# A change to a kernel

A Trainium2 kernel in raw Bass. Each change is traced through the code before it is run; then its result is given, and at the end why.

## The inputs

From the reference program:

~~~python
D_MODEL = 1024
BATCH = 1
SEQ = 512
DEPTH = 1
CHUNK = 64
Q_BLOCK = 128
ROPE_THETA = 500000.0
EPS = 1e-6
NEG = -1e30
MLA_HEADS = 8
MLA_Q_LORA = 384
MLA_KV_LORA = 256
MLA_NOPE = 64
MLA_ROPE = 32
MLA_V = 64
DSA_HEADS = 8
DSA_HEAD_DIM = 64
DSA_ROT = DSA_HEAD_DIM // 4
IDX_HEADS = 8
IDX_DIM = 64
IDX_ROT = IDX_DIM // 4
DSA_TOPK_MAX = 256
N_GROUPS = 8
EXPERTS_PER_GROUP = 4
N_EXPERTS = N_GROUPS * EXPERTS_PER_GROUP
EXPERT_FF = 256
TOPK_IN_GROUP = 2
IN_SIZES = (
    MLA_Q_LORA,
    MLA_KV_LORA,
    MLA_ROPE,
    DSA_HEADS * DSA_HEAD_DIM,
    DSA_HEADS * DSA_HEAD_DIM,
    DSA_HEADS * DSA_HEAD_DIM,
    IDX_HEADS * IDX_DIM,
    IDX_DIM,
    IDX_HEADS,
    D_MODEL,
    D_MODEL,
)
IN_WIDTH = sum(IN_SIZES)
MEM_LEN = 256
HEAD_DIM = 64
SB_HEADS = 8
SB_WIDTH = SB_HEADS * HEAD_DIM
DIL_CONFIG = ((128, 1), (512, 4), (2048, 16))
N_DIL_GROUPS = 3
DIL_HEADS_PER_GROUP = 4
DIL_HEADS = N_DIL_GROUPS * DIL_HEADS_PER_GROUP
DIL_WIDTH = DIL_HEADS * HEAD_DIM
def setup_inputs(seed=0):
    out = dict(first_inputs(seed))
    for name, value in second_inputs(seed + 1).items():
        if name != "x":
            out[name + "_2"] = value
    return out
def setup_inputs(seed=0):
    import zlib
    import numpy as np
    out = dict(_drawn_inputs(seed))
    spreads = {}
    factors = {'mla_q_norm_g': 4.127,
     'mla_kv_norm_g': 3.608,
     'b_router_group': 4.617,
     'b_router_expert': 5.729,
     'g_mix_2': 5.387,
     'g_mem_2': 8.0,
     'g_q_dil_2': 8.0,
     'g_k_dil_2': 8.0,
     'g_q_mem_2': 8.0,
     'g_k_mem_2': 8.0,
     'b_gate_2': 8.0,
     'g_ffn_2': 41.086}
    for name, (base, spread) in spreads.items():
        noise = np.random.default_rng([zlib.crc32(name.encode()), seed]).standard_normal(out[name].shape)
        drawn = base * np.exp(spread * noise) if base else spread * noise
        out[name] = __import__('jax').numpy.asarray(drawn.astype(out[name].dtype))
    for name, factor in factors.items():
        out[name] = (out[name] * factor).astype(out[name].dtype)
    return out
~~~

## The kernel

This version passes the check below. Parts that the changes do not touch are left out, as marked.

~~~python
from contextlib import ExitStack
import numpy as np
import concourse.bass as bass
from concourse import mybir
F32 = mybir.dt.float32
F32R = mybir.dt.float32r
U32 = mybir.dt.uint32
I32 = mybir.dt.int32
ALU = mybir.AluOpType
ACT = mybir.ActivationFunctionType
AX = mybir.AxisListType
EPS = 1e-6
# ... lines 13 to 135 left out
    def up(self, by):
        self.value += by
        return self.sem, by
# ... lines 139 to 145 left out
def r(a):
    return a.bitcast(F32R)
def span(k, w=128):
    return slice(w * k, w * k + w)
def program(nc, d, out, sizes):
    ctx = ExitStack()
    with ctx:
# ... lines 153 to 173 left out
        def sems(names, new=False):
            return [sem(n, new) for n in names.split()]
        bank = [ctx.enter_context(nc.psum_tensor(f"bank{k}", [128, 512], F32))[:, :] for k in range(8)]
# ... lines 177 to 184 left out
        in_x, in_c, in_g = sems("in_x in_c in_g")
        n_sq, n_var, n_root, n_rows, n_turn, n_keptA, n_keptV = sems("n_sq n_var n_root n_rows n_turn n_keptA n_keptV")
        cw = ctx.enter_context(ExitStack())
        HT, HTl = sb2("HT", [128, 8, 512], cw)
        NS = 3
        W2 = [sb2(f"W{k}", [128, 4096], cw) for k in range(NS)]
        w_in = [sem(f"w_in{k}") for k in range(NS)]
# ... lines 192 to 194 left out
        FREE = {}
        def w_src(n):
            return d["weights"][int(offs[n]):int(offs[n + 1])].rearrange("(p f) -> p f", p=128)
        def load_weights(e, upto):
            for n in range(loaded[0], upto):
                if n >= NS:
                    e.wait_ge(*FREE[n - NS])
                e.dma_start(W2[n % NS][0][:, 0:sizes[n]], w_src(n)).then_inc(*w_in[n % NS].up(16))
            loaded[0] = max(loaded[0], upto)
        def wait_weight(e, n):
            e.wait_ge(*w_in[n % NS](16 * (n // NS) + 16))
        def weight(n):
            return W2[n % NS][0][:, 0:sizes[n]]
# ... lines 208 to 213 left out
        def act_inverse_root(e, o, v):
            k = as_(e.activation(o, v, ACT.Ln))
            e.wait_ge(as_.sem, k)
            return e.activation(o, o, ACT.Exp, scale=-0.5)
# ... lines 218 to 232 left out
        class Norm:
            def __init__(self, c, tag, use, turn, dst, gain, rows=None):
                self.use, self.turn, self.dst, self.gain = use, turn, dst, gg(gain)
# ... lines 236 to 250 left out
            def pe_turn(self, e):
                for k in range(8):
# ... lines 253 to 256 left out
                    i.then_inc(*n_turn.up(1))
            def act_keep(self, e):
                for k in range(0, 8, 2):
                    e.wait_ge(*n_turn(8 * self.turn + k + 1))
                    e.activation(self.dst[:, k, :], bank[k], ACT.Copy, scale=self.gain[:, k:k + 1]).then_inc(*n_keptA.up(1))
            def dve_keep(self, e):
                for k in range(1, 8, 2):
                    e.wait_ge(*n_turn(8 * self.turn + k + 1))
                    e.tensor_scalar(self.dst[:, k, :], bank[k], self.gain[:, k:k + 1], None, ALU.mult).then_inc(*n_keptV.up(1))
            def wait(self, e):
                e.wait_ge(*n_keptA(4 * self.turn))
                e.wait_ge(*n_keptV(4 * self.turn))
# ... lines 269 to 273 left out
        ht = lambda k, tb: HT[:, k, span(tb)]
# ... lines 275 to 286 left out
        class Attention:
            def __init__(self, c, tag, banks, blocks, heads, q, k, v, keys, bias, scale, width, P, PT, ON, oT):
                self.banks, self.heads, self.q, self.k, self.v, self.keys = banks, heads, q, k, v, keys
                self.bias, self.scale, self.width, self.P, self.PT, self.ON, self.oT = bias, scale, width, P, PT, ON, oT
# ... lines 291 to 293 left out
                (self.scored, self.reduced, self.powered, self.turned, self.keptA, self.keptV, self.valued,
                 self.normed, self.flipped, self.stored) = sems(" ".join(
# ... lines 296 to 337 left out
            def dve(self, e, step):
# ... lines 339 to 360 left out
                if 0 <= n < self.n:
# ... lines 362 to 364 left out
                    if self.bias:
                        if n >= len(self.P):
                            e.wait_ge(*self.turned(n - len(self.P) + 1))
                        e.tensor_tensor_reduce(self.P[n % len(self.P)][:, 0:kn], self.banks[0][:, 0:kn], self.bias(i, h), -self.scale, 3e38,
                                               ALU.add, ALU.min, self.NM[:, n:n + 1]).then_inc(*self.reduced.up(1))
                    else:
                        k = vs(e.tensor_reduce(self.MX[:, n:n + 1], self.banks[0][:, 0:kn], AX.X, ALU.max))
                        e.wait_ge(vs.sem, k)
                        e.tensor_scalar(self.NM[:, n:n + 1], self.MX[:, n:n + 1], -self.scale, None, ALU.mult).then_inc(*self.reduced.up(1))
            def act(self, e, step):
# ... lines 375 to 389 left out
                if 0 <= n < self.n:
# ... lines 391 to 396 left out
                    e.activation(p, p if self.bias else self.banks[0][:, 0:kn], ACT.Exp, bias=self.NM[:, n:n + 1],
                                 scale=-1.0 if self.bias else self.scale, accum_out=self.RS[:, n:n + 1]).then_inc(*self.powered.up(1))
# ... lines 399 to 403 left out
        with ExitStack() as c0:
# ... lines 405 to 408 left out
            with ExitStack() as c1:
                norm = Norm(c1, "mix", 0, 0, None, "mix")
                t_hi, t_lo = sems("t_hi t_lo")
                with nc.Block() as block:
# ... lines 413 to 419 left out
                    def _(e):
# ... lines 421 to 425 left out
                        for k in range(8):
                            e.wait_ge(*n_turn(k + 1))
                            e.activation(r(HTh[:, k, :]), bank[k], ACT.Copy, scale=norm.gain[:, k:k + 1]).then_inc(*t_hi.up(1))
                    @block.vector
                    def _(e):
# ... lines 431 to 433 left out
                        for k in range(8):
                            e.wait_ge(*t_hi(k + 1))
                            e.scalar_tensor_tensor(r(HTl[:, k, :]), bank[k], norm.gain[:, k:k + 1], HTh[:, k, :], ALU.mult, ALU.subtract).then_inc(*t_lo.up(1))
# ... lines 437 to 440 left out
            with ExitStack() as c1:
# ... lines 442 to 450 left out
                RH = [nc.alloc_sbuf_tensor_at(f"RH{n}", [128, 4096], F32, offset=at)[:, :] for n, at in enumerate((kaT_at, qaT_at))]
# ... lines 452 to 461 left out
                r_prod, r_out, r_sq, r_var, r_root, r_work, r_turn, r_keep = sems("r_prod r_out r_sq r_var r_root r_work r_turn r_keep")
                i_logit, i_relu, i_sum = sems("i_logit i_relu i_sum")
                q_hi, q_lo = sems("q_hi q_lo")
# ... lines 465 to 473 left out
                def quarter(t, j):
                    c = slice(2 * j * WIDTH[t], (2 * j + 2) * WIDTH[t])
                    return weight(t)[:, c], RH[t % 2][:, c], W2[t % NS][1][:, c]
                def act_quarter(e, t, j):
                    raw, hi, lo = quarter(t, j)
# ... lines 479 to 482 left out
                    e.activation(r(hi), raw, ACT.Copy).then_inc(*q_hi.up(1))
                def dve_quarter(e, t, j):
                    raw, hi, lo = quarter(t, j)
                    e.wait_ge(*q_hi(4 * t + j + 1))
                    e.tensor_tensor(r(lo), raw, hi, ALU.subtract).then_inc(*q_lo.up(1))
# ... lines 488 to 491 left out
                def index_units(step):
                    lo, hi = (upto(s) + 2 if upto(s) else 0 for s in (step - 1, step))
                    return [u for u in range(24) if lo <= place(u) < hi]
# ... lines 495 to 501 left out
                def act_relu(e, u):
# ... lines 503 to 506 left out
                    e.activation(RL[u % 2][:, 0:128 * i + 128], bank[6 + u % 2][:, 0:128 * i + 128], ACT.Relu, scale=0.125).then_inc(*i_relu.up(1))
# ... lines 508 to 533 left out
                for t in range(10):
                    FREE[t] = r_prod(4 * t + 4)
                with nc.Block() as block:
# ... lines 537 to 540 left out
                    def _(e):
                        for step in range(45):
                            n = step
                            if n < 40:
# ... lines 545 to 551 left out
                                w, nw = weight(t), WIDTH[t]
                                bk = bank[n % 2][:, 0:nw]
                                if t < 6:
                                    hi, lo = RH[t % 2], W2[t % NS][1]
                                    for k in range(8):
# ... lines 557 to 559 left out
                                        e.matmul(bk, r(HTl[:, k, a]), r(hi[:, c]), start=k == 0, stop=False)
                                        e.matmul(bk, r(HTh[:, k, a]), r(lo[:, c]), start=False, stop=False)
                                        i = e.matmul(bk, r(HTh[:, k, a]), r(hi[:, c]), start=False, stop=k == 7)
# ... lines 563 to 589 left out
                    def _(e):
                        for j in range(4):
                            act_quarter(e, 0, j)
                        for step in range(45):
# ... lines 594 to 616 left out
                            if n in at:
# ... lines 618 to 622 left out
                                if t == 0:
                                    for j in range(3):
                                        e.activation(cqT[:, j, span(tb)], b0[:, span(j)], ACT.Copy, scale=gg("cq")[:, j:j + 1])
                                    e.activation(kiT[:, span(tb)], b0[:, 384:512], ACT.Copy).then_inc(*r_keep.up(1))
                                elif t == 5:
                                    e.activation(ckvT[:, 0, span(tb)], b0[:, 0:128], ACT.Copy, scale=gg("ckv")[:, 0:1])
                                    e.activation(ckvT[:, 1, span(tb)], b0[:, 128:256], ACT.Copy, scale=gg("ckv")[:, 1:2]).then_inc(*r_keep.up(1))
# ... lines 630 to 720 left out
            class Gates:
                def __init__(self, c, tag, tiles, out_tiles, branches, width, bias, split=False):
# ... lines 723 to 731 left out
                    (self.h_hi, self.h_lo, self.w_hi, self.w_lo, self.gated, self.sig, self.projected, self.mul, self.y_sum, self.y_hi, self.y_lo,
                     self.x_mm, self.x_add, self.p_hi, self.p_lo, self.o_hi, self.o_lo) = sems(" ".join(n + tag for n in (
                         "h_hi", "h_lo", "w_hi", "w_lo", "gated", "sig", "projected", "mul", "y_sum", "y_hi", "y_lo", "x_mm", "x_add", "p_hi", "p_lo", "o_hi", "o_lo")))
                    for m in range(8):
                        for t in {tiles(m), branches[0][2](m)[0]}:
                            FREE[t] = self.projected(nb * m + nb)
                    for n in range(2):
                        FREE[out_tiles[n]] = self.x_mm(4 * n + 4)
                def parts(self, n):
                    t = self.tiles(n) if n < 8 else self.out_tiles[n - 8]
                    w = 8 * self.width if n < 8 else 4096
                    return t, w, self.WH[n % 2][:, 0:w], W2[t % NS][1][:, 0:w]
                def branch_part(self, n):
                    t = self.tiles(n)
                    c = slice(8 * self.width, 8 * self.width + 128 * sum(kk for oT, kk, where in self.branches))
                    return weight(t)[:, c], self.WH[n % 2][:, c], W2[t % NS][1][:, c]
                def act_split(self, e, n):
                    t, w, hi, lo = self.parts(n)
# ... lines 750 to 752 left out
                    e.activation(r(hi), weight(t)[:, 0:w], ACT.Copy).then_inc(*self.w_hi.up(1))
                    if self.split and n < 8:
                        raw, hi, lo = self.branch_part(n)
                        e.activation(r(hi), raw, ACT.Copy).then_inc(*self.p_hi.up(1))
                def dve_split(self, e, n):
                    t, w, hi, lo = self.parts(n)
                    e.wait_ge(*self.w_hi(n + 1))
                    e.tensor_tensor(r(lo), weight(t)[:, 0:w], hi, ALU.subtract).then_inc(*self.w_lo.up(1))
                    if self.split and n < 8:
                        raw, hi, lo = self.branch_part(n)
                        e.wait_ge(*self.p_hi(n + 1))
                        e.tensor_tensor(r(lo), raw, hi, ALU.subtract).then_inc(*self.p_lo.up(1))
                def pe_project(self, e, m, b, bk):
                    oT, kk, where = self.branches[b]
                    tile, off = where(m)
                    if self.split:
# ... lines 769 to 772 left out
                        for k in range(kk):
                            c = slice(off + 128 * k, off + 128 * k + 128)
                            hi, lo = self.WH[m % 2][:, c], W2[tile % NS][1][:, c]
                            e.matmul(bk, r(lo), r(self.OH[b][:, k, :]), start=k == 0, stop=False)
                            e.matmul(bk, r(hi), r(low[:, k, :]), start=False, stop=False)
                            f = e.matmul(bk, r(hi), r(self.OH[b][:, k, :]), start=False, stop=k == kk - 1)
                        return f
                    wait_weight(e, tile)
                    for k in range(kk):
                        f = e.matmul(bk, weight(tile)[:, off + 128 * k:off + 128 * k + 128], oT[:, k, :], start=k == 0, stop=k == kk - 1)
                    return f
                def pe(self, e):
                    warm(e, 5, 7)
                    for m in range(8):
                        t, w, hi, lo = self.parts(m)
                        hi, lo = (x.rearrange("p (k n) -> p k n", k=8) for x in (hi, lo))
                        e.wait_ge(*self.w_lo(m + 1))
                        for b in range(self.nb):
# ... lines 791 to 794 left out
                            for k in range(8):
                                if u == 0 and not self.split:
                                    e.wait_ge(*self.h_lo(k + 1))
                                e.matmul(bk, r(lo[:, k, span(b)]), r(self.HTh[:, k, :]), start=k == 0, stop=False)
                                e.matmul(bk, r(hi[:, k, span(b)]), r(HTl[:, k, :]), start=False, stop=False)
                                f = e.matmul(bk, r(hi[:, k, span(b)]), r(self.HTh[:, k, :]), start=False, stop=k == 7)
# ... lines 801 to 804 left out
                    for n in range(2):
                        t, w, hi, lo = self.parts(8 + n)
                        e.wait_ge(*self.w_lo(9 + n))
                        for u, ks in (((0, range(7)), (1, range(7)), (0, range(7, 8)), (1, range(7, 8)), (2, range(8)), (3, range(8))) if n == 0 else
# ... lines 809 to 816 left out
                            for k in ks:
# ... lines 818 to 820 left out
                                e.matmul(bk, r(self.YL[:, k, a]), r(hi[:, b]), start=k == 0, stop=False)
                                e.matmul(bk, r(self.YH[:, k, a]), r(lo[:, b]), start=False, stop=False)
                                f = e.matmul(bk, r(self.YH[:, k, a]), r(hi[:, b]), start=False, stop=k == 7)
                            if ks[-1] == 7:
                                f.then_inc(*self.x_mm.up(1))
                def act(self, e):
# ... lines 827 to 830 left out
                    else:
                        for k in range(8):
                            e.activation(r(self.HTh[:, k, :]), HT[:, k, :], ACT.Copy).then_inc(*self.h_hi.up(1))
# ... lines 834 to 853 left out
                def dve(self, e):
                    self.dve_split(e, 0)
                    if self.split:
                        for b, (oT, kk, where) in enumerate(self.branches):
                            e.wait_ge(*self.o_hi(b + 1))
                            e.tensor_tensor(r(oT[1]), oT[0], self.OH[b], ALU.subtract).then_inc(*self.o_lo.up(1))
                    else:
                        for k in range(8):
                            e.wait_ge(*self.h_hi(k + 1))
                            e.tensor_tensor(r(HTl[:, k, :]), HT[:, k, :], self.HTh[:, k, :], ALU.subtract).then_inc(*self.h_lo.up(1))
                    self.dve_split(e, 1)
                    for m in range(8):
# ... lines 866 to 881 left out
                        e.tensor_tensor(r(self.YL[:, m, :]), g[0], self.YH[:, m, :], ALU.subtract).then_inc(*self.y_lo.up(1))
# ... lines 883 to 888 left out
            with ExitStack() as c1:
                ZR = sb("ZR", [128, 257], c1)
                zeros, hs_zero = sems("zeros hs_zero")
# ... lines 892 to 928 left out
        with ExitStack() as c0:
            second_at = nc.sbuf_base
            XN = sb("XN", [128, 4, 1028], c0)
            UP = [sb2(f"UP{n}", [128, 4096], c0) for n in range(2)] + [tuple(x.rearrange("p k n -> p (k n)") for x in (HT, HTl))]
            DN = [sb2(f"DN{n}", [128, 2048], c0) for n in range(3)]
# ... lines 934 to 939 left out
            def load_up(e, n):
                x = 4 * SEQ[n][0] + SEQ[n][1]
                e.dma_start(UP[n % 3][0], d["wup"][span(x), :]).then_inc(*up_in[n % 3].up(16))
            def load_dn(e, n):
                x = 4 * SEQ[n][0] + SEQ[n][1]
                e.dma_start(DN[n % 3][0], d["wdn"][span(x), :]).then_inc(*dn_in[n % 3].up(16))
            UH = [W2[0][1], W2[1][1]]
            DH = [W2[2][1][:, span(n, 2048)] for n in range(2)]
            (m_hturn, m_hxh, m_hxl, m_uph, m_upl, m_dnh, m_dnl, m_up, m_silu, m_hn, m_turn, m_hhh, m_hhl, m_down, m_out, m_add) = sems(
                "m_hturn m_hxh m_hxl m_uph m_upl m_dnh m_dnl m_up m_silu m_hn m_turn m_hhh m_hhl m_down m_out m_add")
            def act_up(e, n):
# ... lines 951 to 953 left out
                for half_ in range(2):
                    c = span(half_, 2048)
                    e.activation(r(UH[n % 2][:, c]), UP[n % 3][0][:, c], ACT.Copy).then_inc(*m_uph.up(1))
            def dve_up(e, n):
                for half_ in range(2):
                    c = span(half_, 2048)
                    e.wait_ge(*m_uph(2 * n + half_ + 1))
                    e.tensor_tensor(r(UP[n % 3][1][:, c]), UP[n % 3][0][:, c], UH[n % 2][:, c], ALU.subtract).then_inc(*m_upl.up(1))
            scattered = sem("scattered", True)
            with ExitStack() as c1:
                norm = Norm(c1, "ffn", 1, 1, HT, "ffn", rows=XN)
# ... lines 965 to 976 left out
                e_logit, e_off, e_exp, e_off2, e_exp2, e_count, e_group, e_slot = sems("e_logit e_off e_exp e_off2 e_exp2 e_count e_group e_slot")
                FREE[20] = e_logit(1)
                col = lambda a: a.unsqueeze(2)
                with nc.Block() as block:
# ... lines 981 to 990 left out
                    def _(e):
# ... lines 992 to 995 left out
                        for tb in range(4):
                            for k in range(8):
                                i = e.matmul(bank[0][:, span(tb, 40)], ht(k, tb), weight(20)[:, span(k, 40)], start=k == 0, stop=k == 7)
# ... lines 999 to 1009 left out
                    def _(e):
                        norm.act_sums(e)
                        norm.act_root(e)
                        for k in range(0, 8, 2):
                            e.wait_ge(*n_turn(8 + k + 1))
                            e.activation(HT[:, k, :], bank[k], ACT.Copy).then_inc(*n_keptA.up(1))
# ... lines 1016 to 1022 left out
                    def _(e):
# ... lines 1024 to 1030 left out
                        for k in range(1, 8, 2):
                            e.wait_ge(*n_turn(8 + k + 1))
                            e.tensor_copy(HT[:, k, :], bank[k]).then_inc(*n_keptV.up(1))
# ... lines 1034 to 1040 left out
                        e.tensor_tensor(EX, LG[:, :, 0:8], g8[:, :, 0:1].to_broadcast([128, 4, 8]), ALU.subtract).then_inc(*e_off.up(1))
# ... lines 1042 to 1057 left out
                        e.tensor_tensor(s1[:, 2, :], g2[:, :, 1], g2[:, :, 0], ALU.subtract).then_inc(*e_off2.up(1))
# ... lines 1059 to 1081 left out
                        then(e.tensor_tensor(T8, EN, TL, ALU.subtract))
                        then(e.tensor_scalar(T9, T8, float(NT - 1), 128.0, ALU.add, ALU.mult))
                        then(e.tensor_tensor(T9, T9, G8, ALU.subtract))
                        then(e.scalar_tensor_tensor(OVER, RK[:, 0:4, :], 127.5, T9.unsqueeze(1).to_broadcast([128, 4, 8]), ALU.is_gt, ALU.mult))
                        then(e.tensor_tensor(OVER, OVER, G8.unsqueeze(1).to_broadcast([128, 4, 8]), ALU.add))
                        then(e.tensor_tensor(RK[:, 0:4, :], RK[:, 0:4, :], OVER, ALU.add))
                        then(e.tensor_tensor(RK[:, 0:4, :], RK[:, 0:4, :], GO, ALU.mult))
                        then(e.tensor_reduce(SF, RK[:, 0:4, :], AX.X, ALU.add))
                        e.tensor_copy(SL_, SF).then_inc(*e_slot.up(1))
                        then(e.tensor_tensor(GT, EN.unsqueeze(1).to_broadcast([128, NO, 8]),
                                             col(cc("iota")[:, 0:NO]).to_broadcast([128, NO, 8]), ALU.is_le))
                        then(e.tensor_reduce(GI, GT, AX.X, ALU.add))
                        then(e.tensor_scalar(GI, GI, 512.0, None, ALU.mult))
                        then(e.tensor_tensor(IF, cc("rows").unsqueeze(1).to_broadcast([128, NO, 4]), col(GI).to_broadcast([128, NO, 4]), ALU.add))
                        e.tensor_copy(IX, IF.rearrange("p a b -> p (a b)")).then_inc(*e_slot.up(1))
                    @block.gpsimd
                    def _(e):
                        e.wait_ge(vs.sem, vs.n)
                        e.wait_ge(*e_slot(1))
                        for tb in range(4):
                            e.indirect_dma_start(HS[:, :], bass.IndirectOffsetOnAxis(ap=SL_[:, tb:tb + 1], axis=0), XN[:, tb, :], None).then_inc(*scattered.up(16))
            OT = XN[:, 0, 0:1024]
            place = lambda t: 1 + (t % 2 if t < NT else 2)
            HR = lambda t: XN[:, place(t), :]
            HXh, HXl = ([sb(f"{x}{n}", [128, 8, 128], c0) for n in range(3)] for x in ("HXh", "HXl"))
            SLU, HN = ([sb(f"{x}{n}", [128, 256], c0) for n in range(2)] for x in ("SLU", "HN"))
            HHh, HHl = ([sb(f"{x}{n}", [128, 256], c0) for n in range(3)] for x in ("HHh", "HHl"))
            hr_in, os_done = [sem(f"hr_in{n}") for n in range(3)], sem("os_done")
            yg_in = sems("yg_in0 yg_in1 yg_in2 yg_in3", True)
            FREE[18], FREE[19], FREE[20] = m_up(NU - 1), m_up(NU), m_down(NU)
            def before(t):
                return t - 2 if t < NT else t - 1 if t > NT else -1
            def load_rows(e, t):
                if before(t) >= 0:
                    e.wait_ge(*m_hn(LAST_AT[before(t)] + 1))
                e.dma_start(HR(t), HS[span(t), :]).then_inc(*hr_in[place(t) - 1].up(16))
            def pe_build(e, t, part):
                b = BUILT[t, part]
                if part == 0:
                    e.wait_ge(*hr_in[place(t) - 1](16 * (t // 2 if t < NT else t - NT) + 16))
                if b:
                    e.wait_ge(*m_hxl(b))
                for q in range(4):
                    i = e.transpose(bank[3][:, span(q)], HR(t)[:, span(4 * part + q)], ident)
                i.then_inc(*m_hturn.up(1))
            def act_build(e, t, part):
                b = BUILT[t, part]
                e.wait_ge(*m_hturn(b + 1))
                if before(t) >= 0:
                    e.wait_ge(*m_up(LAST_AT[before(t)] + 1))
                e.activation(r(HXh[place(t) - 1][:, span(part, 4), :]), bank[3].rearrange("p (a b) -> p a b", a=4), ACT.Copy).then_inc(*m_hxh.up(1))
            def dve_build(e, t, part):
                b = BUILT[t, part]
                e.wait_ge(*m_hxh(b + 1))
                s = span(part, 4)
                e.tensor_tensor(r(HXl[place(t) - 1][:, s, :]), bank[3].rearrange("p (a b) -> p a b", a=4), HXh[place(t) - 1][:, s, :], ALU.subtract).then_inc(*m_hxl.up(1))
            qT, kT = (nc.alloc_sbuf_tensor_at(f"s{x}T", [128, 4, 512], F32, offset=second_at + 57344 + 8192 * n)[:, :, :] for n, x in enumerate("qk"))
            rows2 = UP[0][0].rearrange("p (b n) -> p b n", b=4)
            SQ, VA, RT, TM = (SLU[0][:, span(n, 8)] for n in range(4))
# ... lines 1141 to 1148 stand in the diff
                    e.wait_ge(*f_gain(tb + 1))
# ... lines 1150 to 1156 stand in the diff
                e.wait_ge(*f_sq(8))
                k = vs(e.tensor_scalar(VA[:, 0:4], SQ[:, 0:4], 1.0 / 1024, EPS, ALU.mult, ALU.add))
                e.wait_ge(vs.sem, k)
                k = vs(e.tensor_scalar(TM[:, 0:4], VA[:, 0:4], EPS, None, ALU.mult))
                e.wait_ge(vs.sem, k)
                e.scalar_tensor_tensor(VA[:, 4:8], SQ[:, 4:8], 1.0 / 1024, TM[:, 0:4], ALU.mult, ALU.add).then_inc(*f_var.up(1))
                e.wait_ge(*f_root(1))
# ... lines 1164 to 1170 stand in the diff
                norm2.pe_turn(e)
# ... lines 1172 to 1181 stand in the diff
            def act_down(e, n):
                e.wait_ge(*(dn_in if NORMAL(n) else dn_over)[n % 3](nth(n)))
                if n >= 2:
                    e.wait_ge(*m_down(n - 1))
                e.activation(r(DH[n % 2]), DN[n % 3][0], ACT.Copy).then_inc(*m_dnh.up(1))
            def dve_down(e, n):
                e.wait_ge(*m_dnh(n + 1))
                e.tensor_tensor(r(DN[n % 3][1]), DN[n % 3][0], DH[n % 2], ALU.subtract).then_inc(*m_dnl.up(1))
            with nc.Block() as block:
                @block.gpsimd
                def _(e):
                    for step in range(-3, NU):
                        n = step + 3
                        if 2 <= n < NU and not NORMAL(n):
                            x = 4 * (SEQ[n][0] - NT) + SEQ[n][1]
                            if n >= 3:
                                e.wait_ge(*m_up(n - 2))
                            e.indirect_dma_start(UP[n % 3][0], None, d["wup"][:, :], bass.IndirectOffsetOnAxis(ap=IX[:, x:x + 1], axis=0),
                                                 bounds_check=4095, oob_is_err=False).then_inc(*up_over[n % 3].up(16))
                        n = step + 1
                        if 3 <= n < NU and not NORMAL(n):
                            x = 4 * (SEQ[n][0] - NT) + SEQ[n][1]
                            e.wait_ge(*m_down(n - 2))
                            e.indirect_dma_start(DN[n % 3][0], None, d["wdn"][:, :], bass.IndirectOffsetOnAxis(ap=IX[:, x:x + 1], axis=0),
                                                 bounds_check=4095, oob_is_err=False).then_inc(*dn_over[n % 3].up(16))
                    e.wait_ge(*os_done(16 * (NT + NO)))
                    for tb in range(4):
                        off = bass.IndirectOffsetOnAxis(ap=SL_[:, tb:tb + 1], axis=0)
                        e.indirect_dma_start(XN[:, tb, 0:1024], None, OS[:, :], off).then_inc(*yg_in[tb].up(16))
                @block.sync
                def _(e):
                    e.wait_ge(*scattered(64))
                    for t in (0, 1, NT):
                        load_rows(e, t)
                    load_up(e, 2)
                    for step in range(NU + 2):
                        n = step + 3
                        if n < NU and NORMAL(n):
                            e.wait_ge(*m_up(n - 2))
                            load_up(e, n)
                        n = step
                        if n < NU and SEQ[n][1] == 3:
                            t = SEQ[n][0] + (2 if NORMAL(n) else 1)
                            if t < (NT if NORMAL(n) else NT + NO):
                                load_rows(e, t)
                        n = step + 1
                        if 3 <= n < NU and NORMAL(n):
                            e.wait_ge(*m_down(n - 2))
                            load_dn(e, n)
                        if step == NU + 1:
                            load_weights(e, 23)
                        n = step - 2
                        if 0 <= n < NU and SEQ[n][1] == 3:
                            t = SEQ[n][0]
                            e.wait_ge(*m_out(2 * ENDED.index(t) + 2))
                            e.dma_start(OS[span(t), :], OT).then_inc(*os_done.up(16))
# ... lines 1238 to 1241 left out
                def _(e):
# ... lines 1243 to 1245 left out
                    for step in range(NU + 2):
                        n = step
                        if n < NU:
                            t = SEQ[n][0]
                            xh, xl, wh, wl = HXh[place(t) - 1], HXl[place(t) - 1], UH[n % 2], UP[n % 3][1]
# ... lines 1251 to 1270 left out
                        if 0 <= n < NU:
# ... lines 1272 to 1277 left out
                            hh, hl, wh, wl = HHh[n % 3], HHl[n % 3], DH[n % 2], DN[n % 3][1]
# ... lines 1279 to 1289 left out
                @block.scalar
                def _(e):
                    for t, part in builds(-2) + builds(-1):
                        act_build(e, t, part)
                    for step in range(NU + 2):
                        n = step
                        if n < NU:
                            e.wait_ge(*m_up(n + 1))
                            if n >= 2:
                                e.wait_ge(*m_hn(n - 1))
                            e.activation(SLU[n % 2], bank[n % 2][:, 0:256], ACT.Silu).then_inc(*m_silu.up(1))
                        n = step - 1
                        if 0 <= n < NU:
                            e.wait_ge(*m_turn(n + 1))
                            if n >= 3:
                                e.wait_ge(*m_down(n - 2))
                            e.activation(r(HHh[n % 3]), bank[2][:, 0:256], ACT.Copy).then_inc(*m_hhh.up(1))
                            act_down(e, n)
                        n = step + 2
                        if n < NU:
                            act_up(e, n)
                        n = step - 2
                        if 0 <= n < NU and SEQ[n][1] == 3:
                            t = SEQ[n][0]
                            e.wait_ge(*m_down(n + 1))
                            if ENDED.index(t):
                                e.wait_ge(*os_done(16 * ENDED.index(t)))
                            for half_ in range(2):
                                e.activation(OT[:, span(half_, 512)], bank[(4 if t < NT else 6) + half_], ACT.Copy).then_inc(*m_out.up(1))
                        for t, part in builds(step):
                            act_build(e, t, part)
                    act_two_norms(e)
                    for u in range(0, 8, 2):
                        e.wait_ge(*q_mm(u + 1))
                        e.activation((qT, kT)[u // 4][:, u % 4, :], bank[u], ACT.Copy, scale=(0.125, 1.0)[u // 4]).then_inc(*q_keptA.up(1))
                @block.vector
                def _(e):
                    dve_up(e, 1)
                    for t, part in builds(-2) + builds(-1):
                        dve_build(e, t, part)
                    for step in range(NU + 2):
                        n = step
                        if n < NU:
                            t, x = SEQ[n]
                            e.wait_ge(*m_silu(n + 1))
                            if n >= 2:
                                e.wait_ge(*m_turn(n - 1))
                            e.scalar_tensor_tensor(HN[n % 2], SLU[n % 2], HR(t)[:, 1024 + x:1025 + x], bank[n % 2][:, 256:512],
                                                   ALU.mult, ALU.mult).then_inc(*m_hn.up(1))
                        n = step - 1
                        if 0 <= n < NU:
                            e.wait_ge(*m_hhh(n + 1))
                            e.tensor_tensor(r(HHl[n % 3]), bank[2][:, 0:256], HHh[n % 3], ALU.subtract).then_inc(*m_hhl.up(1))
                            dve_down(e, n)
                        n = step + 2
                        if n < NU:
# ... lines 1346 to 1351 stand in the diff
                        e.wait_ge(*m_add(tb + 1))
                        e.tensor_tensor(XN[:, tb, 0:1024], X[:, tb, :], gg("final"), ALU.mult).then_inc(*f_gain.up(1))
                    dve_two_norms(e)
                    for u in range(1, 8, 2):
                        e.wait_ge(*q_mm(u + 1))
                        e.tensor_scalar((qT, kT)[u // 4][:, u % 4, :], bank[u], (0.125, 1.0)[u // 4], None, ALU.mult).then_inc(*q_keptV.up(1))
        release()
        with ExitStack() as c0:
            oTs = sb("oTs", [128, 4, 512], c0)
            oTd = sb("oTd", [128, 2, 512], c0)
            oTm = sb("oTm", [128, 4, 512], c0)
            ca = c0.enter_context(ExitStack())
            dqT = sb("dqT", [128, 6, 512], ca)
            dkT = sb("dkT", [128, 6, 512], ca)
            dvN = sb("dvN", [128, 3, 4, 256], ca)
            hd = lambda h: slice(64 * (h % 2), 64 * (h % 2) + 64)
            def cols(a, g, b):
                if g == 0:
                    return a[:, span(b)]
                if g == 1:
                    return a.rearrange("p (t b) -> p b t", b=4)[:, b, :]
                return a.rearrange("p (l b r) -> p b r l", b=4, r=4)[:, b, :, :]
            def dve_squares(e, sq, ss, var, src, width, used, inc):
                if used[1]:
                    e.wait_ge(*used)
                k = vs(e.tensor_tensor(sq, src, src, ALU.mult))
                e.wait_ge(vs.sem, k)
                k = vs(e.tensor_reduce(ss, sq, AX.X, ALU.add))
                e.wait_ge(vs.sem, k)
                e.tensor_scalar(var, ss, 1.0 / width, EPS, ALU.mult, ALU.add).then_inc(*inc.up(1))
            def dve_headnorm(e, src, heads, width, gain, scale, o, var, t):
                dve_newton(e, o, var, t, True)
                k = vs(e.tensor_tensor(src, src, o.unsqueeze(2).to_broadcast([128, heads, width]), ALU.mult))
                e.wait_ge(vs.sem, k)
                g = gg(gain).unsqueeze(1).to_broadcast([128, heads, width])
                if scale is not None:
                    return e.scalar_tensor_tensor(src, src, scale, g, ALU.mult, ALU.mult)
                return e.tensor_tensor(src, src, g, ALU.mult)
            with ExitStack() as c1:
                assert nc.sbuf_base == second_at + 57344
                for name in ("sqT_", "skT_"):
                    sb(name, [128, 4, 512], c1)
                svs = sb("svs", [128, 4, 512], c1)
                Z = [sb(f"Z{n}", [128, 512], c1) for n in range(4)] + [oTm[:, n, :] for n in (0, 1)]
                A1 = [sb(f"A1{n}", [128, 512], c1) for n in range(2)] + [oTm[:, 2, :]]
                SPL = [sb(f"SPL{n}", [128, 512], c1) for n in range(2)]
                PT = [sb(f"PTs{n}", [128, 512], c1) for n in range(2)]
                ON = oTm[:, 3, :]
                SV = [sb(f"SV{n}", [128, 384], c1) for n in range(4)]
                sq = sb("sqh", [128, 6, 64], c1)
                ss, va_, rt, tm = (sb(n, [128, 6], c1) for n in ("ssh", "vah", "rth", "tmh"))
                HP = oTd.rearrange("p a (b n) -> p (a b) n", b=4)
                (s_score, s_mask, s_abs, s_keep, s_sum, s_power, s_turn, s_ptA, s_ptV, s_value, s_rows, s_flip, s_out) = sems(
                    "s_score s_mask s_abs s_keep s_sum s_power s_turn s_ptA s_ptV s_value s_rows s_flip s_out")
                j_mm, j_out, j_var, j_root, j_norm, j_turn, j_keepA, j_keepV, j_cols, j_valA, j_valV = sems(
# ... lines 1407 to 1446 left out
                def act_stick(e, step):
# ... lines 1448 to 1473 left out
                    if 0 <= n < 32:
# ... lines 1475 to 1481 left out
                        k = as_(e.activation(a, a, ACT.Exp, scale=-1.0))
                        e.wait_ge(as_.sem, k)
                        e.activation(a, a, ACT.Ln, bias=1.0).then_inc(*s_keep.up(1))
                def dve_stick(e, step):
# ... lines 1486 to 1493 left out
                    if 0 <= n < 32:
# ... lines 1495 to 1503 left out
                        e.tensor_tensor(z, z, p, ALU.subtract).then_inc(*s_sum.up(1))
# ... lines 1505 to 1511 left out
                def job(u):
# ... lines 1513 to 1517 left out
                    return 28 + g, 256, lambda k: HP[:, k, :] if g == 2 else cols(HT[:, k, :], g, b)
                for t in range(23, 31):
                    FREE[t] = j_mm(4 * (t - 23) + 4)
                def pe_jobs(e, step):
                    u = step
                    if u < 32:
# ... lines 1524 to 1529 left out
                        for k in range(8):
                            i = e.matmul(bank[4 + u % 2][:, 0:w], lhs(k), weight(t)[:, span(k, w)], start=k == 0, stop=k == 7)
# ... lines 1532 to 1576 left out
                def dve_jobs(e, step):
                    u = step
                    if 28 <= u < 32:
# ... lines 1580 to 1582 left out
                        src = HT.rearrange("p k (l b r) -> p b k r l", b=4, r=4)[:, b]
# ... lines 1584 to 1615 left out
            with ExitStack() as c1:
# ... lines 1617 to 1633 left out
                (bd_in, me_in, k_sq, k_var, k_root, k_rows, k_turn, k_kept, k_mm, k_out, k_hvar, k_hroot, k_norm, k_flip, k_store) = sems(
                    "bd_in me_in k_sq k_var k_root k_rows k_turn k_kept k_mm k_out k_hvar k_hroot k_norm k_flip k_store")
                x_ln, x_ls, x_flip, x_lt, x_off, x_exp, x_w, x_sel, x_mix = sems("x_ln x_ls x_flip x_lt x_off x_exp x_w x_sel x_mix")
# ... lines 1637 to 1661 left out
                FREE[31], FREE[32], FREE[33] = k_mm(4), k_mm(6), k_mm(8)
                JOB0, ATT0 = 2, 16
                def pe_memory(e, step):
# ... lines 1665 to 1675 left out
                    if 0 <= u < 8:
# ... lines 1677 to 1682 left out
                        for k in range(8):
                            lhs = ht(k, u) if u < 4 else MT[:, k, span(u % 2)]
                            i = e.matmul(bank[4 + u % 2], lhs, weight(t)[:, span(k, 512)], start=k == 0, stop=k == 7)
# ... lines 1686 to 1699 left out
                def act_memory(e, step):
# ... lines 1701 to 1706 left out
                    if step == 1:
                        for k in range(8):
                            if k % 2 == 0:
                                e.wait_ge(*k_turn(k // 2 + 1))
                            i = e.activation(MT[:, k, :], bank[4 + k // 2][:, span(k % 2, 256)], ACT.Copy, scale=gg("mem2")[:, k:k + 1])
# ... lines 1712 to 1767 left out
                def dve_mix(e):
                    e.wait_ge(*x_ln(1))
                    e.tensor_tensor(LS.rearrange("p i h -> p (i h)"), att_d.RI, att_d.NM, ALU.subtract).then_inc(*x_ls.up(1))
# ... lines 1771 to 1780 left out
                    e.tensor_tensor(LT, LT, m3, ALU.subtract).then_inc(*x_off.up(1))
# ... lines 1782 to 1839 left out
        with ExitStack() as c0:
# ... lines 1841 to 1850 left out
            UR = [sb2(f"UR{n}", [128, 2048], cu) for n in range(3)]
            UH = [sb2(f"UH{n}", [128, 2048], cu) for n in range(2)]
            row_in = [sem(f"row_in{n}", True) for n in range(RR)]
            r_used, r_gelu, r_gate, r_ids, g_in, g_mul = sems("r_used r_gelu r_gate r_ids g_in g_mul")
            u_in, v_in = [sem(f"u_in{n}") for n in range(3)], [sem(f"v_in{n}") for n in range(2)]
            ld, ws_done, ga_done = sem("ld"), [sem(f"ws_done{n}") for n in range(2)], [sem(f"ga_done{n}") for n in range(4)]
            f_hi, f_lo, f_mm, f_gelu = sems("f_hi f_lo f_mm f_gelu")
# ... lines 1858 to 1868 left out
            def dve_u(e, n):
                e.wait_ge(*f_hi(n + 1))
                e.tensor_tensor(r(UR[n % 3][1]), UR[n % 3][0], UH[n % 2][1], ALU.subtract).then_inc(*f_lo.up(1))
            def pe_first(e, q, bk, prior):
                n, j = divmod(q, 2)
                bk = bk[:, 0:NT3]
                hi, lo = v28(UH[n % 2][1])[:, j], v28(UR[n % 3][1])[:, j]
# ... lines 1876 to 1878 left out
                for k in range(8):
                    e.matmul(bk, r(lo[:, k, :]), r(HH_[:, k, 0:NT3]), start=k == 0, stop=False)
                    e.matmul(bk, r(hi[:, k, :]), r(HL_[:, k, 0:NT3]), start=False, stop=False)
                    i = e.matmul(bk, r(hi[:, k, :]), r(HH_[:, k, 0:NT3]), start=False, stop=k == 7)
# ... lines 1883 to 1916 left out
            g_prod, g_hi, g_lo, v_hi, v_lo, y_mm, y_add = sems("g_prod g_hi g_lo v_hi v_lo y_mm y_add")
# ... lines 1918 to 1946 left out
            def dve_gate(e, g):
                e.wait_ge(*g_hi(g + 1))
                e.tensor_tensor(r(GL[g % 2]), AV[g % 2], GH[g % 2], ALU.subtract).then_inc(*g_lo.up(1))
# ... lines 1950 to 1955 left out
            def dve_v(e, n):
                c = span(n % 2, 512)
                e.wait_ge(*v_hi(n + 1))
                e.tensor_tensor(r(VR[n // 2 % 2][1][:, :, c]), VR[n // 2 % 2][0][:, :, c], VH[n % 3], ALU.subtract).then_inc(*v_lo.up(1))
            with ExitStack() as cx:
# ... lines 1961 to 1972 left out
                p_wh, p_wl, p_q, p_qt, p_sc, p_sk, p_top = sems("p_wh p_wl p_q p_qt p_sc p_sk p_top")
# ... lines 1974 to 1987 left out
                def dve_q(e, h):
                    e.wait_ge(*p_wh(h + 1))
                    e.tensor_tensor(r(QW[h % 2][1]), QW[h % 2][0], QH[h % 2], ALU.subtract).then_inc(*p_wl.up(1))
# ... lines 1991 to 2068 left out
                c_off, c_exp, c_sel, c_flip, c_ia, h_one, h_hot, o_mm, o_copy = sems("c_off c_exp c_sel c_flip c_ia h_one h_hot o_mm o_copy")
# ... lines 2070 to 2073 left out
                def dve_chosen(e, tb, part):
# ... lines 2075 to 2101 left out
                    elif part in (9, 12):
# ... lines 2103 to 2106 left out
                        if part == 12:
                            e.tensor_tensor(PF[:, 0], S16, S16[:, :, 0:1].to_broadcast([128, 8, 16]), ALU.subtract).then_inc(*c_off.up(1))
# ... lines 2109 to 2146 left out
                def act_hot(e, n):
                    e.wait_ge(*h_one(n + 1))
                    for j in range(4):
                        t = 4 * n + j
                        i = e.activation(OB[n % 3][:, j, :], OB[n % 3][:, j, :], ACT.Copy, scale=IA[:, 2, t:t + 1])
# ... lines 2152 to 2221 left out
                with nc.Block() as block:
# ... lines 2223 to 2271 left out
                    def _(e):
                        warm(e, 6, 7)
                        norm.pe_turn(e)
                        e.wait_ge(*n_keptV(8 + 4))
                        warm(e, 5, 0)
                        e.wait_ge(*n_keptV(8 + 8))
# ... lines 2278 to 2293 left out
                    def _(e):
# ... lines 2295 to 2297 left out
                        for k in range(8):
                            e.wait_ge(*n_turn(24 + k + 1))
                            e.activation(r(HH_[:, k, :]), bank[k], ACT.Copy, scale=norm.gain[:, k:k + 1]).then_inc(*n_keptA.up(1))
# ... lines 2301 to 2335 left out
                    def _(e):
                        norm.dve_rows(e)
                        dve_q(e, 0)
                        for k in range(8):
                            e.wait_ge(*n_keptA(8 + k + 1))
                            e.scalar_tensor_tensor(r(HL_[:, k, :]), bank[k], norm.gain[:, k:k + 1], HH_[:, k, :], ALU.mult, ALU.subtract).then_inc(*n_keptV.up(1))
# ... lines 2342 to 2399 left out
~~~

## The check

Each version is built for the chip and then run in the instruction-level simulator with its race detector on. The run must end, and the outputs must be finite and agree with the reference within bounds. A version can fail by a data race, a semaphore race, a deadlock, NaN or inf, wrong values, a read of memory that it has not written, or a refusal by the build. The simulator fills memory that was never written with NaN and refuses most reads of bytes that still belong to an earlier tile. The race detector takes semaphore waits and drains, with what follows from them, as order. Queue order serves between TensorE's matmuls and transposes, except in the row-tile case below; on another engine it does not order a compute instruction's write after an earlier compute instruction's read, whatever the distance. It also counts as data races, when nothing orders them, two engines on one PSUM bank and 32-partition quadrant, reads included; two matmuls from different row tiles of one tiling mode into one bank and quadrant; and two Pool instructions in which different Q7 cores both read or both write the same 16 partitions, the cores being counted from each operand's start partition. A wait on an engine's compute instruction covers its earlier compute instructions. Most reads of SBUF or PSUM bytes last written under another tensor's name are refused, padding included.

## Change 1, to the kernel above

~~~diff
--- before.py
+++ after.py
@@ -1141,8 +1141,22 @@
             norm2 = Norm(c0, "mix2", None, 2, HT, "mix2", rows=rows2)
             f_gain, f_sq, f_var, f_root, f_fin, q_mm, q_keptA, q_keptV = sems("f_gain f_sq f_var f_root f_fin q_mm q_keptA q_keptV")
             FREE[21], FREE[22] = q_mm(4), q_mm(8)
+            h2h = UP[1][1].rearrange("p (k n) -> p k n", k=8)
+            h2l = lambda k: DN[k // 4][1][:, span(k % 4, 512)]
+            second_hi = {21: W2[2][1], 22: UP[0][1]}
+            FREE[20] = q_mm(4)
+            h2_hi, h2_lo, qw_hi, qw_lo = sems("h2_hi h2_lo qw_hi qw_lo")
+            def act_second(e, t):
+                wait_weight(e, t)
+                for n in range(2):
+                    e.activation(r(second_hi[t][:, span(n, 2048)]), weight(t)[:, span(n, 2048)], ACT.Copy).then_inc(*qw_hi.up(1))
+            def dve_second(e, t):
+                for n in range(2):
+                    e.wait_ge(*qw_hi(2 * (t - 21) + n + 1))
+                    e.tensor_tensor(r(W2[t % NS][1][:, span(n, 2048)]), weight(t)[:, span(n, 2048)], second_hi[t][:, span(n, 2048)], ALU.subtract).then_inc(*qw_lo.up(1))
             def act_two_norms(e):
                 e.activation(SLU[1][:, 0:1], cc("ones")[:, 0:1], ACT.Sqrt)
+                act_second(e, 21)
                 for tb in range(4):
                     e.wait_ge(*m_add(tb + 1))
                     e.activation(UP[1][0][:, span(tb, 1024)], X[:, tb, :], ACT.Square, accum_out=SQ[:, tb:tb + 1]).then_inc(*f_sq.up(1))
@@ -1150,7 +1164,12 @@
                     e.activation(rows2[:, tb, :], XN[:, tb, 0:1024], ACT.Square, accum_out=SQ[:, 4 + tb:5 + tb]).then_inc(*f_sq.up(1))
                 e.wait_ge(*f_var(1))
                 e.activation(RT, VA, ACT.Sqrt).then_inc(*f_root.up(1))
-                norm2.act_keep(e)
+                for k in range(8):
+                    e.wait_ge(*n_turn(16 + k + 1))
+                    e.activation(r(h2h[:, k, :]), bank[k], ACT.Copy, scale=norm2.gain[:, k:k + 1]).then_inc(*h2_hi.up(1))
+                    if k % 2 == 0:
+                        e.activation(HT[:, k, :], bank[k], ACT.Copy, scale=norm2.gain[:, k:k + 1]).then_inc(*n_keptA.up(1))
+                act_second(e, 22)
                 for tb in range(4):
                     e.activation(X[:, tb, :], XN[:, tb, 0:1024], ACT.Copy, scale=RT[:, tb:tb + 1]).then_inc(*f_fin.up(1))
             def dve_two_norms(e):
@@ -1164,7 +1183,12 @@
                 dve_newton(e, RT, VA, TM)
                 for b in range(4):
                     e.tensor_scalar(rows2[:, b, :], XN[:, b, 0:1024], RT[:, 4 + b:5 + b], None, ALU.mult).then_inc(*n_rows.up(1))
-                norm2.dve_keep(e)
+                for k in range(8):
+                    e.wait_ge(*h2_hi(k + 1))
+                    e.scalar_tensor_tensor(r(h2l(k)), bank[k], norm2.gain[:, k:k + 1], h2h[:, k, :], ALU.mult, ALU.subtract).then_inc(*h2_lo.up(1))
+                    if k % 2:
+                        e.tensor_scalar(HT[:, k, :], bank[k], norm2.gain[:, k:k + 1], None, ALU.mult).then_inc(*n_keptV.up(1))
+                dve_second(e, 22)
             def pe_first_products(e):
                 e.wait_ge(*m_add(3))
                 warm(e, 6, 7)
@@ -1172,10 +1196,14 @@
                 norm2.wait(e)
                 for u in range(8):
                     t, j = 21 + u // 4, u % 4
-                    wait_weight(e, t)
-                    wv = weight(t).rearrange("p (k n) -> p k n", k=8)
+                    e.wait_ge(*qw_lo(2 * (t - 21) + 2))
+                    hi, lo = (x.rearrange("p (k n) -> p k n", k=8) for x in (second_hi[t], W2[t % NS][1]))
                     for k in range(8):
-                        i = e.matmul(bank[u], wv[:, k, span(j)], HT[:, k, :], start=k == 0, stop=k == 7)
+                        if u == 0:
+                            e.wait_ge(*h2_lo(k + 1))
+                        e.matmul(bank[u], r(lo[:, k, span(j)]), r(h2h[:, k, :]), start=k == 0, stop=False)
+                        e.matmul(bank[u], r(hi[:, k, span(j)]), r(h2l(k)), start=False, stop=False)
+                        i = e.matmul(bank[u], r(hi[:, k, span(j)]), r(h2h[:, k, :]), start=False, stop=k == 7)
                     i.then_inc(*q_mm.up(1))
             def builds(step):
                 return [(t, part) for at, t, part in BUILDS if at == step]
@@ -1346,6 +1374,7 @@
                             dve_up(e, n)
                         for t, part in builds(step):
                             dve_build(e, t, part)
+                    dve_second(e, 21)
                     for tb in range(4):
                         e.wait_ge(*yg_in[tb](16))
                         e.tensor_tensor(X[:, tb, :], X[:, tb, :], XN[:, tb, 0:1024], ALU.add).then_inc(*m_add.up(1))
~~~

### Trace

1. Hunks in order.
 - Hunk 1: names `h2h` (`UP[1][1]`, 8×512), `h2l(k)` (`DN[0][1]` for k 0..3, `DN[1][1]` for k 4..7) and `second_hi` (21: `W2[2][1]`, 22: `UP[0][1]`). It resets `FREE[20]` to `q_mm(4)`, adds semaphores `h2_hi h2_lo qw_hi qw_lo`, defines `act_second` and `dve_second`, and calls `act_second(e, 21)` at the start of `act_two_norms`.
 - Hunk 2: replaces `norm2.act_keep(e)` by an ACT loop over all 8 banks that writes `h2h`, with the even `HT` blocks written after; then calls `act_second(e, 22)`.
 - Hunk 3: replaces `norm2.dve_keep(e)` by a DVE loop over all 8 banks that writes `h2l`, with the odd `HT` blocks after; then calls `dve_second(e, 22)`.
 - Hunk 4: PE waits `qw_lo` and `h2_lo` and issues three products per k into `bank[u]`.
 - Hunk 5: DVE runs `dve_second(e, 21)` before the residual adds.

2. Aliasing in `sb2`. Its body is left out. With 4-byte elements, two separate copies of each pair would take 96 KiB for `W2`, 32 for `HT`, 64 for `UP` and 48 for `DN`, or 240 KiB. That exceeds the usable 208 KiB, so at least some pairs must share bytes. In-place forms such as `r(UP[n % 3][1]...), UP[n % 3][0]...` fit that. Sharing is used below as the likely reading only.

3. `act_second(e, 21)`. Does `W2[2][1]` still serve as `DH`? ACT's last trip of the main loop, step NU+1, has n = NU-1 and runs `e.wait_ge(*m_down(n + 1))` = `m_down(NU)` when that unit ends a tile (`SEQ[n][1] == 3`). The last unit of a four-part sequence should do so, though the `SEQ` definition is not printed. The raw weight is guarded by `wait_weight(e, 21)`. Sync issues `load_weights(e, 23)` at step NU+1, before its last row store, and loads 21 and 22 wait for `FREE[18]` = `m_up(NU-1)` and `FREE[19]` = `m_up(NU)`. Neither needs anything from the new code, so no cycle forms here.

4. `dve_second(e, 21)`: trips n = 0, 1 wait `qw_hi(1)`, `qw_hi(2)`; for 22 the waits are `qw_hi(3)`, `qw_hi(4)`. ACT increments twice per call, in the order 21 then 22. PE waits `qw_lo(2)` for u 0..3 and `qw_lo(4)` for u 4..7. The counts match. `W2[0][1]` and `W2[1][1]` were `UH`, whose last readers are covered by the m_up counts behind the loads.

5. `FREE[20]`. `load_weights(e, 23)` stops at n = 22, so it never consults entry 20. Weight 23 goes into slot 2 and now waits for `q_mm(4)`, after the reads of `second_hi[21]` by u 0..3. That agrees with the new use.

6. `h2h` and `second_hi[22]`. The squares write `UP[1][0]`, and ACT passes `f_var(1)`, which DVE raises after `f_sq(8)`, before it writes `h2h`; so the earlier writes are complete. `UP[0][1]` may share bytes with `rows2`; its readers are the transposes, and ACT has waited `n_turn(24)` at k = 7 before `act_second(e, 22)`. Both close.

7. Keep loop, k = 0. ACT waits `n_turn(17)` and issues `e.activation(r(h2h[:, 0, :]), bank[0], ...).then_inc(*h2_hi.up(1))`. Since 0 is even, it then issues `e.activation(HT[:, 0, :], bank[0], ...).then_inc(*n_keptA.up(1))`. DVE waits `h2_hi(1)` and issues `e.scalar_tensor_tensor(r(h2l(0)), bank[0], ...)`. Does anything order ACT's second read of bank 0 against DVE's read? `h2_hi(1)` is raised by ACT's first read, so the second one is not covered by it. DVE waits for no `n_keptA`, and ACT waits for no `h2_lo`. Both instructions become ready when the first activation completes, on bank 0 and all four quadrants. The Trainium skill's PSUM page counts ScalarE-read with VectorE-read on one bank and quadrant as a collision, with wrong data for colliding readers. The check also names reads on one bank. This is an unordered pair on every schedule.

8. Other trips. k = 2, 4 and 6 repeat it. At k = 1, ACT reads bank 1 once; DVE's two reads both follow `h2_hi(2)`, so that bank is ordered. At k = 7 the same holds. Thus the odd banks are clean and the four even ones are not. The removed code split the banks by parity, with ACT on even and DVE on odd, and never had two readers of one bank.

9. Operand rules: the DVE op takes one tensor from PSUM, one from SBUF and a [128,1] gain, the same form as the printed `HTl` line. The matmuls use the same `r(...)` operands as the other split products. No new SBUF allocation appears. Nothing here points to a build refusal; whether four more semaphores fit cannot be told, since `sem` is unprinted.

10. Product stage. `h2_lo(k + 1)` is awaited at u = 0 for each k, covering `h2h` too, since DVE read it after `h2_hi`. Bank u is written after `norm2.wait(e)`, and at u = 0, k = 0 after `h2_lo(1)`. For u = 1, `h2_lo(8)` has been passed, so DVE's subtract reads of every bank are over; ACT's even reads are covered by `n_keptA(8)`.

11. Output placement. `qT` is at `second_at + 57344`, 8192 bytes, and `kT` follows. With shared pairs, XN is 4·1028·4 = 16448 bytes, UP ends at 49216, DN0 is 49216–57408 and DN1 is 57408–65600. `qT` spans 57344–65536, over the last 64 bytes of DN0 and nearly all of DN1, where `h2l(4..7)` lives. ACT writes `qT[:, 0, :]` after `q_mm(1)`, while PE reads `h2l` for u = 1..7. No wait holds ACT for `q_mm(8)`. With fully separate pairs instead, `UP[1][1]` would start at 65600, inside `kT`, so `h2h` would be hit in the same way. This is a second fault: a race, and possibly a read of bytes written under another name.

12. Weighing. The bank-0 read pair of step 7 comes earlier, rests wholly on printed lines and is unordered whatever the timing. The `qT` overlap follows later and is mostly also a race. The forecast is that the detector reports ACT and DVE on one PSUM bank in the norm keep loop.

Verdict before the run: it fails with a data race (chance of passing: 3 in 100).

### Result

The version failed with a data race.

~~~text
PsumBankConflict: PSUM bank conflict (core 0): DVE READ(bank0) and the earlier Activation READ(bank0) both use PSUM bank 0, partitions 0-31, and nothing orders them: the earlier instruction is Activation instruction #606 and engine DVE is only synchronized with Activation instructions through #605.
Prior Instruction I-8327 : ACT Activation out=[dt.float32@HT_set:[[4096, 128], [1, 512]]] in=[dt.float32@bank0_set:[[512, 128], [1, 512]], 0, dt.float32@G_set+16:[[1520, 128], [1, 1]], 0] func=ActivationFunctionType.Copy  update:S[n_keptA]++1
Current Instruction I-8926 : DVE TensorScalarPtr wait:S[h2_hi]>=1 out=[dt.float32r@DN0r_4645_set:[[2048, 128], [1, 512]]] in=[dt.float32@bank0_set:[[512, 128], [1, 512]], dt.float32@G_set+16:[[1520, 128], [1, 1]], dt.float32@UP1r_4644_set:[[4096, 128], [1, 512]]] op0=AluOpType.mult reverse0=False op1=AluOpType.subtract reverse1=False apply_transpose=False is_tensor_scalar_addr=False is_scalar_tensor_tensor=True is_tensor_tensor_scan=False negate_second_output=False  update:S[h2_lo]++1
~~~

## Trying a fix

Step 7 found it: ACT #606 is the `n_keptA` copy out of `bank0`, while DVE's `h2_hi` >= 1 covers only #605. Raising `h2_hi` last orders both reads. Step 11's overlap of `qT` with `h2l` must go too; the finished `HXh` and `HXl` tiles can hold `h2l`.

~~~diff
--- before.py
+++ after.py
@@ -1143,5 +1143,6 @@
             FREE[21], FREE[22] = q_mm(4), q_mm(8)
             h2h = UP[1][1].rearrange("p (k n) -> p k n", k=8)
-            h2l = lambda k: DN[k // 4][1][:, span(k % 4, 512)]
+            h2l_parts = [x.rearrange("p k n -> p (k n)") for x in HXh + HXl]
+            h2l = lambda k: h2l_parts[k // 2][:, span(k % 2, 512)]
             second_hi = {21: W2[2][1], 22: UP[0][1]}
             FREE[20] = q_mm(4)
@@ -1167,7 +1168,7 @@
                 for k in range(8):
                     e.wait_ge(*n_turn(16 + k + 1))
-                    e.activation(r(h2h[:, k, :]), bank[k], ACT.Copy, scale=norm2.gain[:, k:k + 1]).then_inc(*h2_hi.up(1))
                     if k % 2 == 0:
                         e.activation(HT[:, k, :], bank[k], ACT.Copy, scale=norm2.gain[:, k:k + 1]).then_inc(*n_keptA.up(1))
+                    e.activation(r(h2h[:, k, :]), bank[k], ACT.Copy, scale=norm2.gain[:, k:k + 1]).then_inc(*h2_hi.up(1))
                 act_second(e, 22)
                 for tb in range(4):
~~~

`h2_hi(k + 1)` now follows both ACT reads of bank k, with every count unchanged. Eight blocks fill `HXh` 0 to 2 and `HXl` 0; with shared pairs they start no lower than 73792, above the end of `kT` at 73728. DVE reaches them after `m_silu(NU)`, which follows `m_up(NU)` and so their last products. No space is added. The risk left is a hazard in unprinted lines or a different `sb2` layout. Chance of passing: 82 in 100.

The patched version passed the check.

The run confirms the reordered ACT reads and the new place of `h2l` together; neither hunk was tested alone, and the patched version was not run on a chip. The patch cures the bank fault by order, keeping the three split products. DVE's subtract on an even bank now waits for both ACT reads of that bank. That `HXh` starts above `kT` rests on the left-out `sb2`, as the forecast grants. A wait on `n_keptA` before DVE's even subtracts would also order the reads.

## Why change 1 failed

The deciding rule is the check's: two engines on one PSUM bank and quadrant, reads included, need a wait, or an order that follows from waits or drains, between them. Before the change, `act_keep` took the even banks and `dve_keep` the odd ones, so no bank had two readers.

A chip would be harmed: the Trainium skill's PSUM page measures the same for ScalarE-read with VectorE-read on one bank and quadrant, an error with mostly wrong read data. The two reads here can overlap, since no wait separates them.

The trace in hindsight. The forecast was right, and step 7 decided it. Steps 7 and 8 hold.

Step 11's second fault was never reached, since the failing run stopped earlier, and no run tested it alone. Its sums recount: DN1 at 57408–65600 against `qT` at 57344–65536, if pairs share bytes. The patched version does not have it under that layout, since `HXh` and `HXl` are allocated after `DN`.

Step 2's sharing rests on the left-out `sb2` body, though step 11 tried both layouts. Step 3 relies on the unprinted `SEQ`. The passing run settles step 9's doubt: the build took the new semaphores and operands.

To carry over. When one engine gains a second access to a PSUM bank after the instruction that signals another engine using the same bank and quadrant, check that the later access is ordered too; a semaphore on the first access does not cover it.
